# A change to a kernel

A Trainium2 kernel in Tile for eight cores. Each change is traced through the code before it is run; then its result is given, and at the end why.

## The inputs

From the reference program:

~~~python
D_MODEL = 2048
BATCH = 1
SEQ = 256
DEPTH = 2
CHUNK = 64
EPS = 1e-6
NEG_INF = -1e30
RET_HEADS = 8
RET_DK = D_MODEL // 16
RET_DV = D_MODEL // 16
RET_QK = RET_HEADS * RET_DK
RET_WIDTH = RET_HEADS * RET_DV
ROPE_BASE = 10000.0
POOL_WIDTH = D_MODEL - RET_WIDTH
POOL_WINDOWS = (2, 4, 8, 16)
POOL_GROUPS = len(POOL_WINDOWS)
POOL_GROUP_DIM = POOL_WIDTH // POOL_GROUPS
ATTN_HEADS = 32
KV_HEADS = 4
HEAD_DIM = D_MODEL // ATTN_HEADS
WINDOW = 128
WINDOW_CHUNKS = WINDOW // CHUNK
D_FF = 4 * D_MODEL
EVEN_IN = 2 * RET_QK + 2 * RET_WIDTH + POOL_WIDTH
ODD_IN = (ATTN_HEADS + 2 * KV_HEADS) * HEAD_DIM
N_EVEN = (DEPTH + 1) // 2
N_ODD = DEPTH // 2
kernel_name = "hybrid_retention_pool_swa_trunk"
_drawn_inputs = setup_float32
def setup_float32(seed: int = 0) -> dict:
    key = jax.random.key(0)
    ks = jax.random.split(key, 16)
    f32 = jnp.float32
    nrm = lambda k, shape, scale: (jax.random.normal(k, shape, f32) * scale)
    return {
        "x": nrm(ks[0], (BATCH, SEQ, D_MODEL), 1.0),
        "mix_norm": 1.0 + nrm(ks[1], (DEPTH, D_MODEL), 0.05),
        "mlp_norm": 1.0 + nrm(ks[2], (DEPTH, D_MODEL), 0.05),
        "w1": nrm(ks[3], (DEPTH, D_MODEL, D_FF), D_MODEL ** -0.5),
        "w2": nrm(ks[4], (DEPTH, D_FF, D_MODEL), D_FF ** -0.5),
        "rp_w_in": nrm(ks[5], (N_EVEN, D_MODEL, EVEN_IN), D_MODEL ** -0.5),
        "pool_w": nrm(ks[6], (N_EVEN, POOL_GROUPS, POOL_GROUP_DIM, POOL_GROUP_DIM), POOL_GROUP_DIM ** -0.5),
        "pool_scale": 1.0 + nrm(ks[7], (N_EVEN, POOL_WIDTH), 0.1),
        "rp_w_out": nrm(ks[8], (N_EVEN, D_MODEL, D_MODEL), D_MODEL ** -0.5),
        "attn_w_qkv": nrm(ks[9], (N_ODD, D_MODEL, ODD_IN), D_MODEL ** -0.5),
        "attn_b_qkv": nrm(ks[10], (N_ODD, ODD_IN), 0.02),
        "attn_sinks": nrm(ks[11], (N_ODD, ATTN_HEADS), 0.5),
        "attn_w_o": nrm(ks[12], (N_ODD, D_MODEL, D_MODEL), D_MODEL ** -0.5),
        "attn_b_o": nrm(ks[13], (N_ODD, D_MODEL), 0.02),
        "final_norm": 1.0 + nrm(ks[14], (D_MODEL,), 0.05),
    }
def setup_float32(seed=0):
    import zlib
    import numpy as np
    out = dict(_drawn_inputs(seed))
    spreads = {}
    factors = {'attn_b_qkv': 5.333, 'attn_sinks': 8.0, 'attn_b_o': 4.639}
    for name, (base, spread) in spreads.items():
        noise = np.random.default_rng([zlib.crc32(name.encode()), seed]).standard_normal(out[name].shape)
        drawn = base * np.exp(spread * noise) if base else spread * noise
        out[name] = __import__('jax').numpy.asarray(drawn.astype(out[name].dtype))
    for name, factor in factors.items():
        out[name] = (out[name] * factor).astype(out[name].dtype)
    return out
def setup_inputs():
    return {k: jnp.asarray(v).astype(jnp.bfloat16) for k, v in setup_float32(0).items()}
~~~

## The kernel

This version passes the check below.

~~~python
import numpy as np
import ml_dtypes
from concourse import bass, mybir
from concourse.replica_groups import PhysicalAddress, get_dma_mask_from_physical, logical_to_physical_core_id
BF, F32 = mybir.dt.bfloat16, mybir.dt.float32
ALU, ACTF = mybir.AluOpType, mybir.ActivationFunctionType
AX = mybir.AxisListType
PE = mybir.EngineType.PE
G8 = [list(range(8))]
EPS = 1e-6
A8 = ("core_a", "core_b", "hbm")
H8 = ("hbm", "core_a", "core_b")
def input_shard_spec():
    return {
        "x": (None, None, "hbm"),
        "mix_norm": (None, "hbm"),
        "rp_w_in": (None, "hbm", None),
        "w1": (None, None, A8),
        "w2": (None, A8, None),
        "rp_w_out": (None, None, H8),
        "attn_w_o": (None, None, H8),
        "pool_w": (None, ("core_a", "core_b"), None, "hbm"),
        "pool_scale": (None, A8),
        "mlp_norm": (None, H8),
        "final_norm": (H8,),
        "attn_b_o": (None, H8),
        "attn_sinks": (None, A8),
    }
def _tables():
    per = np.zeros((8, 128, 5, 128), np.float64)
    j = np.arange(128)
    for r in range(8):
        g = 1.0 - 2.0 ** (-5.0 - r)
        same = (j[:, None] // 64) <= (j[None, :] // 64)
        per[r, :, 0] = np.where(same, g ** np.abs(j[:, None] - j[None, :]), 0.0) * 128 ** -0.5
        per[r, :, 1] = g ** (128.0 + j[None, :] - j[:, None]) * 128 ** -0.5
        w = (2, 4, 8, 16)[r // 2]
        s, t = np.arange(256)[:, None], np.arange(256)[None, :]
        pm = np.where((s <= t) & (s > t - w), 1.0 / np.minimum(t + 1, w), 0.0) - (s == t)
        per[r, :, 2] = pm[:128, :128]
        per[r, :, 3] = pm[:128, 128:]
        per[r, :, 4] = pm[128:, 128:]
    half = 64
    inv = 10000.0 ** (-np.arange(half) / half)
    ang = np.arange(256)[None, :] * inv[:, None]
    cos = np.concatenate([np.cos(ang), np.cos(ang)], 0)
    sin = np.concatenate([-np.sin(ang), np.sin(ang)], 0)
    com = np.concatenate([np.eye(128), cos, sin], 1)
    return per.astype(ml_dtypes.bfloat16), com.astype(ml_dtypes.bfloat16)
def kernel(tc, ins, outs):
    nc = tc.nc
    out = outs[0]
    per_np, com_np = _tables()
    per_d, com_d = nc.inline_tensor(per_np, "percore_tab"), nc.inline_tensor(com_np, "common_tab")
    pid = nc.sync.partition_id()
    kv, ka, kp = [e.partition_id() % 2 for e in (nc.vector, nc.scalar, nc.tensor)]
    V, S, T, P = nc.vector, nc.scalar, nc.tensor, nc.gpsimd
    with (
        tc.sbuf_pool(name="wt", bufs=1) as wt,
        tc.sbuf_pool(name="sb", bufs=1) as sb,
        tc.psum_pool(name="ps", bufs=1) as ps,
    ):
        def acc():
            return ps.tile([128, 512], F32, name="acc", bufs=5)
        def sm():
            return ps.tile([128, 512], F32, name="sm", bufs=3)
        chain, pend, ev = [], [], [None]
        def sync_dep(a, b, why):
            tc.add_manual_dep(
                a.ins, b.ins.name,
                mybir.DependencyInfo(mybir.DependencyClass.Sync, mybir.DependencyReason.DATA),
                reason=why,
            )
        def load(dst, src, paced=True):
            pend.append((dst, src, paced))
        def flush(n, after=None, small=False):
            first = True
            while pend and (n > 0 or small and not pend[0][2]):
                dst, src, paced = pend.pop(0)
                d = nc.sync.dma_start(out=dst, in_=src)
                if paced:
                    if len(chain) >= 3:
                        sync_dep(d, chain[-3], "pace the weight stream")
                    if after is not None and first:
                        sync_dep(d, after, "let the exchange go first")
                    first = False
                    chain.append(d)
                    n -= 1
        early = wt.tile([128, 4096], BF, name="shared8k_b")
        xin = early[:, 0:2048].rearrange("p (h c) -> p h c", h=2)
        scr = early[:, 2048:4096].bitcast(F32)
        SX = wt.tile([128, 4096], BF, name="Wq")
        com = sb.tile([128, 128 + 512], BF, name="com")
        per = sb.tile([128, 5, 128], BF, name="per")
        vec1 = sb.tile([8, 128], BF, name="vec1")
        vec2 = sb.tile([16, 128], BF, name="vec2")
        bkv_bc = sb.tile([128, 2, 64], BF, name="bkv_bc")
        sk_bc = sb.tile([128, 4], BF, name="sk_bc")
        fg_bc = sb.tile([128, 256], BF, name="fg_bc")
        bo_bc = sb.tile([128, 256], BF, name="bo_bc")
        Win = wt.tile([128, 5, 8, 256], BF, name="shared24k")
        wi = ins["rp_w_in"][0].rearrange("(k p) n -> p k n", p=128)
        load(com[:, 0:128], com_d[:, 0:128], False)
        load(vec1[:], ins["mix_norm"][0].rearrange("(k p) -> k p", p=128), False)
        for h in range(2):
            load(xin[:, h], ins["x"][0, 128 * h:128 * h + 128, :], False)
        half = pid // 2
        for c in (0, 1, 2, 4, 3):
            load(Win[:, c], wi[:, :, bass.ds(1024 * c + half * 256, 256)])
            if c == 4:
                load(com[:, 128:640], com_d[:, 128:640], False)
        load(per[:], per_d[bass.ds(pid, 1)].rearrange("o p a b -> (o p) a b"), False)
        Wpl = wt.tile([128, 2, 128], BF, name="Wpl")
        load(Wpl[:], ins["pool_w"][0, 0].rearrange("(c p) n -> p c n", p=128), False)
        xs = sb.tile([128, 2, 256], BF, name="xs")
        load(xs[:], ins["x"][0, :, bass.ds(half * 256, 256)].rearrange("(h p) c -> p h c", p=128), False)
        load(vec2[0:1], ins["pool_scale"][:, :], False)
        two = lambda ap: ap.rearrange("(m p) -> m p", p=128)
        load(vec2[1:5], ins["mlp_norm"].rearrange("l (m p) -> (l m) p", p=128), False)
        load(vec2[5:7], two(ins["mix_norm"][1, bass.ds(half * 256, 256)]), False)
        load(vec2[7:9], two(ins["attn_b_qkv"][0, bass.ds(pid * 256, 256)]), False)
        Wo0 = wt.tile([128, 16, 256], BF, name="shared8k")
        for c in range(2):
            load(Wo0[:, 8 * c:8 * c + 8], ins["rp_w_out"][0].rearrange("(k p) n -> p k n", p=128)[:, 8 * c:8 * c + 8])
        def load_w1(l, name):
            W = wt.tile([128, 16, 1024], BF, name=name)
            src = ins["w1"][l].rearrange("(k p) n -> p k n", p=128)
            for c in range(4):
                for b in range(2):
                    load(W[:, 8 * b:8 * b + 8, 256 * c:256 * c + 256], src[:, 8 * b:8 * b + 8, 256 * c:256 * c + 256])
            return W
        W1a = load_w1(0, "W1a")
        W2a = wt.tile([128, 8, 2048], BF, name="W2a")
        w2src = [ins["w2"][l].rearrange("(k p) n -> p k n", p=128) for l in range(2)]
        for c in range(8):
            load(W2a[:, c], w2src[0][:, c])
        Wq = wt.tile([128, 16, 256], BF, name="Wq")
        Wkv = wt.tile([128, 2, 16, 64], BF, name="Wkv")
        wq = ins["attn_w_qkv"][0].rearrange("(k p) n -> p k n", p=128)
        load(Wkv[:, 0], wq[:, :, bass.ds(2048 + (pid // 2) * 64, 64)])
        load(Wkv[:, 1], wq[:, :, bass.ds(2304 + (pid // 2) * 64, 64)])
        load(bkv_bc[:, 0], ins["attn_b_qkv"][:, bass.ds(2048 + (pid // 2) * 64, 64)].partition_broadcast(128).rearrange("q o n -> q (o n)"), False)
        load(bkv_bc[:, 1], ins["attn_b_qkv"][:, bass.ds(2304 + (pid // 2) * 64, 64)].partition_broadcast(128).rearrange("q o n -> q (o n)"), False)
        for c in range(2):
            load(Wq[:, 8 * c:8 * c + 8], wq[:, 8 * c:8 * c + 8, bass.ds(pid * 256, 256)])
        load(sk_bc[:], ins["attn_sinks"][:, :].partition_broadcast(128).rearrange("q o n -> q (o n)"), False)
        load(fg_bc[:], ins["final_norm"][:].partition_broadcast(128), False)
        load(bo_bc[:], ins["attn_b_o"][:, :].partition_broadcast(128).rearrange("q o n -> q (o n)"), False)
        Wo1 = wt.tile([128, 16, 256], BF, name="shared8k")
        for c in range(2):
            load(Wo1[:, 8 * c:8 * c + 8], ins["attn_w_o"][0].rearrange("(k p) n -> p k n", p=128)[:, 8 * c:8 * c + 8])
        W1b = load_w1(1, "W1b")
        W2b0 = wt.tile([128, 6, 2048], BF, name="shared24k")
        W2b1 = wt.tile([128, 2, 2048], BF, name="shared8k_b")
        for c in range(8):
            load(W2b0[:, c] if c < 6 else W2b1[:, c - 6], w2src[1][:, c])
        W2 = [lambda k: W2a[:, k], lambda k: W2b0[:, k] if k < 6 else W2b1[:, k - 6]]
        W1 = [W1a, W1b]
        ident = com[:, 0:128]
        cosT, sinT = com[:, 128:384], com[:, 384:640]
        ident_f = sb.tile([128, 128], F32, name="ident_f")
        ones_f = sb.tile([128, 128], F32, name="ones_f")
        ones_b = sb.tile([128, 64], BF, name="ones_b")
        neg = sb.tile([128, 64], BF, name="neg")
        sq_tab = sb.tile([128, 1], F32, name="sq_tab")
        mhalf = sb.tile([128, 1], F32, name="mhalf")
        gain0 = sb.tile([128, 16], F32, name="gain0")
        col = sb.tile([128, 16], F32, name="col")
        skf = sb.tile([128, 4], F32, name="skf")
        kw = [sb.tile([128, 192], BF, name=f"kw{h}") for h in range(2)]
        vs = [sb.tile([128, 64], BF, name=f"vs{h}") for h in range(2)]
        vn = [sb.tile([128, 64], BF, name=f"vn{h}") for h in range(2)]
        EXf = [sb.tile([128, 8, 130], F32, name=f"EX{h}") for h in range(2)]
        EX = [t[:].bitcast(BF) for t in EXf]
        LB = [sb.tile([128, 2048], BF, name=f"LB{h}") for h in range(2)]
        CAT = [t[:].rearrange("p (r a t) -> p r a t", r=8, a=2) for t in LB]
        YR = [[t[:].rearrange("p (s r t) -> p s r t", s=2, r=8)[:, s] for s in range(2)] for t in LB]
        RX = sb.tile([128, 1540], BF, name="RX")
        xres = [sb.tile([128, 256], F32, name=f"xres{h}") for h in range(2)]
        n_sems = 33
        nsem = [0]
        with tc.collective(
            replica_groups=G8,
            shared_outs=[t[:] for t in EXf] + [t[:] for t in LB] + [RX[:]],
            sems=n_sems,
        ) as cc:
            def bcast(dst, src, **kw):
                s = cc.sems[nsem[0]]
                nsem[0] += 1
                inc = cc.remote_dma_broadcast_einops(dst, src, remote_sem=s, **kw)
                cc.wait_inc(s, inc, acquire=[dst])
            def pair_send(pieces):
                slots = []
                for _ in pieces:
                    slots.append(cc.sems[nsem[0]])
                    nsem[0] += 1
                for arm in tc.SwitchCoreId([mybir.EngineType.Pool], n=128):
                    phys = logical_to_physical_core_id(arm.logical ^ 1, arm.node_id_4)
                    to = PhysicalAddress.from_phys(phys, node_id=arm.node_id_4)
                    mask = get_dma_mask_from_physical(arm.pa.phys, phys)
                    for (lo, hi), sl in zip(pieces, slots):
                        cc.remote_dma(RX[:, lo:hi], SX[:, lo:hi], remote_sem=sl, pid=to.pnc, routing_id=to.rid, dma_engine_mask=mask)
                for (lo, hi), sl in zip(pieces, slots):
                    cc.wait_inc(sl, 16, acquire=[RX[:, lo:hi]])
            def adv(g, n=None):
                k = 0
                while n is None or k < n:
                    try:
                        next(g)
                    except StopIteration:
                        return False
                    k += 1
                return True
            def xk(h, k):
                b = k // 2
                return EX[h][:, 2 * (b % 4) + b // 4, 2 + (k % 2) * 128:130 + (k % 2) * 128]
            def x0(h, k):
                return EX[h][:, k // 2, (k % 2) * 128:(k % 2) * 128 + 128]
            def power(dst, src):
                P.tensor_tensor(dst, src, mhalf[:], ALU.pow)
            def stats(ss):
                st = sb.tile([128, 4], F32, name="st", bufs=4)
                V.tensor_scalar(st[:, 3:4], ss, 1.0 / 2048, EPS, ALU.mult, ALU.add)
                V.reciprocal(st[:, 0:1], st[:, 3:4])
                return st
            def stats_rstd(st):
                power(st[:, 1:2], st[:, 3:4])
            def stats_ag(h):
                ss = sb.tile([128, 1], F32, name="ss", bufs=2)
                V.tensor_reduce(ss[:], EXf[h][:, :, 0:130:129], axis=AX.XY, op=ALU.add)
                return stats(ss[:])
            pxs = [None, None]
            def send_prep(h, s):
                if s == 0:
                    pxs[h] = sb.tile([128, 130], F32, name="px", bufs=2)
                sq = sb.tile([128, 128], BF, name="sq", bufs=2)
                S.activation(sq[:], xres[h][:, 128 * s:128 * s + 128], ACTF.Square, accum_out=pxs[h][:, 129 * s:129 * s + 1])
            def send_T(h, s, g0, act=True):
                p = sm()
                T.transpose(p[:, 0:128], xres[h][:, 128 * s:128 * s + 128], ident_f[:])
                dst = pxs[h][:].bitcast(BF)[:, 2 + 128 * s:130 + 128 * s]
                g = col[:, g0 + s:g0 + s + 1]
                if s == 0 and act:
                    S.activation(dst, p[:, 0:128], ACTF.Copy, scale=g)
                else:
                    ev[0] = V.tensor_scalar(dst, p[:, 0:128], g, None, ALU.mult)
            def send_go(h, s=None):
                f = slice(0, 130) if s is None else slice(65 * s, 65 * s + 65)
                bcast(EXf[h][:, :, f], pxs[h][:, f], repeat="R p f -> S p R f")
            def send_piece(h, s, g0):
                send_T(h, s, g0, False)
                send_go(h, s)
            def warm(n, w=512, p=None):
                p = sm() if p is None else p
                for _ in range(n):
                    T.matmul(p[:, 0:w], ident, com[:, 128:640] if w == 512 else ident, start=True, stop=True)
            QK, VV, PG = 0, 512, 772
            def head():
                V.memset(ones_f[:], 1.0)
                V.memset(ones_b[:], 1.0)
                V.memset(neg[:], -1e30)
                P.memset(mhalf[:], -0.5)
                P.memset(vs[0][0:64], 0.0)
                p = sm()
                T.transpose(p[:, 0:4].bitcast(BF), vec1[:], ident[0:8, 0:8])
                V.tensor_copy(gain0[:, 0:8], p[:, 0:4].bitcast(BF))
                V.tensor_copy(ident_f[:], ident)
            st0 = [None, None]
            def xT(h):
                p = acc()
                pb = p[:].bitcast(BF)
                for i in range(8):
                    T.transpose(pb[:, 128 * i:128 * i + 128], xin[:, h, 128 * i:128 * i + 128], ident)
                n = 2 + h
                V.tensor_tensor(
                    EX[h][:, 0:n, 0:256].rearrange("p a (b t) -> p a b t", b=2),
                    pb[:, 0:256 * n].rearrange("p (a b t) -> p a b t", a=n, b=2),
                    gain0[:, 0:2 * n].rearrange("p (a b) -> p a b", a=n).unsqueeze(3).broadcast_to([128, n, 2, 128]),
                    ALU.mult,
                )
                for i in range(2 * n, 8):
                    S.activation(x0(h, i), pb[:, 128 * i:128 * i + 128], ACTF.Copy, scale=gain0[:, i:i + 1])
            def ss_col(t, h):
                return t[:, VV + 256 + 2 * h:VV + 258 + 2 * h].bitcast(F32)
            def xsq(h):
                junk = sb.tile([128, 8, 128], BF, name="ys", bufs=2)
                S.activation(junk[:].rearrange("p a t -> p (a t)"), xin[:, h], ACTF.Square, accum_out=ss_col(SX, h))
            def xstats():
                for h in range(2):
                    ss = sb.tile([128, 1], F32, name="ss", bufs=2)
                    V.tensor_tensor(ss[:], ss_col(SX, h), ss_col(RX, h), ALU.add)
                    st0[h] = stats(ss[:])
                    stats_rstd(st0[h])
            def xstats_half(h):
                V.tensor_scalar(st0[h][:, 2:3], st0[h][:, 1:2], 0.5, None, ALU.mult)
            def cols():
                p = sm()
                pb = p[:, 0:16].bitcast(BF)
                T.transpose(pb[:, 0:9], vec2[0:9], ident[0:9, 0:9])
                V.tensor_copy(col[:, 0:9], pb[:, 0:9])
            qkp, vp, pgp = [None, None], [None], [None, None]
            kr, vv, pp, rts = [None, None], [None, None], [None, None], [None, None]
            def head_ds(k, own):
                return bass.ds(k * 128 if own else 128 - k * 128, 128)
            def part(p, c, n, k, own):
                return p[:, c:c + 256 * n].rearrange("p (n m) -> p n m", n=n)[:, :, head_ds(k, own)]
            def m0_qk(h, s):
                if s == 0:
                    qkp[h] = acc()
                for m in range(2):
                    for k in range(8):
                        c = 256 * s + 128 * m
                        T.matmul(qkp[h][:, c:c + 128], Win[:, s, k, 128 * m:128 * m + 128], x0(h, k),
                                 start=(s + m + k == 0), stop=(k == 7), skip_group_check=True)
                if s == 1:
                    S.copy(SX[:, QK + 256 * h:QK + 256 * h + 256].rearrange("p (s t) -> p s t", s=2), part(qkp[h], 0, 2, ka, False))
            def m0_v(h):
                if h == 0:
                    vp[0] = acc()
                p = vp[0]
                for k in range(8):
                    T.matmul(p[:, 256 * h:256 * h + 256], x0(h, k), Win[:, 2, k],
                             start=(h + k == 0), stop=(k == 7), skip_group_check=True)
                if h == 1:
                    ev[0] = S.copy(SX[:, VV:VV + 256].rearrange("p (h t) -> p h t", h=2), part(p, 0, 2, ka, False))
            def m0_p(h):
                p = pgp[h] = acc()
                for k in range(8):
                    T.matmul(p[:, 0:256], x0(h, k), Win[:, 4, k], start=(k == 0), stop=(k == 7), skip_group_check=True)
            def m0_g(h):
                p = pgp[h]
                for k in range(8):
                    T.matmul(p[:, 256:512], x0(h, k), Win[:, 3, k], start=False, stop=(k == 7), skip_group_check=True)
                c = PG + 384 * h
                S.copy(SX[:, c:c + 256], p[:, 0:256])
                ev[0] = S.copy(SX[:, c + 256:c + 384], part(p, 256, 1, ka, False)[:, 0])
            def plus(dst, c, n=128):
                T.matmul(dst, ident, RX[:, c:c + n], start=False, stop=True, skip_group_check=True)
            def qk_sum(h):
                for s in range(2):
                    plus(part(qkp[h], 256 * s, 1, kp, True)[:, 0], QK + 256 * h + 128 * s)
            def m0_rope(h):
                z = part(qkp[h], 0, 2, kv, True)
                a = sb.tile([128, 2, 128], F32, name="f3", bufs=1)
                b = scr[:, 256 * h:256 * h + 256].rearrange("p (s t) -> p s t", s=2)
                tk = slice(128 * h, 128 * h + 128)
                c = cosT[:, tk].unsqueeze(1).broadcast_to([128, 2, 128])
                V.tensor_tensor(a[:], z, c, ALU.mult)
                for lo, hi in ((0, 64), (64, 0)):
                    V.tensor_tensor(
                        b[lo:lo + 64], z[hi:hi + 64],
                        sinT[lo:lo + 64, tk].unsqueeze(1).broadcast_to([64, 2, 128]), ALU.mult)
                r = sb.tile([128, 2, 128], BF, name="qkr", bufs=2)
                V.tensor_tensor(r[:], a[:], b, ALU.add)
                kr[h] = r
            def m0_vsum():
                for h in range(2):
                    plus(part(vp[0], 256 * h, 1, kp, True)[:, 0], VV + 128 * h)
                v = sb.tile([128, 2, 128], BF, name="v0", bufs=1)
                S.copy(v[:], part(vp[0], 0, 2, ka, True))
                vv[0], vv[1] = v[:, 0], v[:, 1]
            def m0_pg(h):
                c = PG + 384 * h
                p = pgp[h]
                plus(part(p, 256, 1, kp, True)[:, 0], c + 256)
                plus(p[:, 0:256], c, 256)
                g = part(p, 256, 1, ka, True)[:, 0]
                pt = sb.tile([128, 256], BF, name="pt", bufs=2)
                S.activation(pt[:], p[:, 0:256], ACTF.Copy, scale=st0[h][:, 1:2])
                pp[h] = pt
                th = sb.tile([128, 128], F32, name="th", bufs=2)
                S.activation(th[:], g, ACTF.Tanh, scale=st0[h][:, 2:3])
                ths[h] = th
            def m0_gate(h):
                gt = sb.tile([128, 128], F32, name="gt", bufs=2)
                V.scalar_tensor_tensor(gt[:], ths[h][:], 1.0, part(pgp[h], 256, 1, kv, True)[:, 0], ALU.add, ALU.mult)
                rt = sb.tile([128, 128], BF, name="rt", bufs=2)
                V.tensor_tensor(rt[:], ons[h][:], gt[:], ALU.mult)
                rts[h] = rt
            avo, mvs, ths = [None, None], [None, None], [None, None]
            cps, ons, dTs = [None, None], [None, None], [None, None]
            def m0_score(h):
                srcs = [(0, 0)] if h == 0 else [(0, 1), (1, 0)]
                p = sm()
                for n, (j, blk) in enumerate(srcs):
                    T.matmul(p[:, 128 * n:128 * n + 128], kr[j][:, 1], kr[h][:, 0], start=True, stop=True)
                sT = []
                for n, (j, blk) in enumerate(srcs):
                    s = sb.tile([128, 128], BF, name="sT", bufs=3)
                    V.scalar_tensor_tensor(s[:], p[:, 128 * n:128 * n + 128], st0[j][:, 0:1], per[:, blk], ALU.mult, ALU.mult)
                    sT.append((s, j))
                return sT
            def m0_av(h, sT):
                st = st0[h]
                o = sm()
                avo[h] = o
                for n, (s, j) in enumerate(sT):
                    T.matmul(o[:, 0:128], s[:], vv[j], start=(n == 0), stop=(n == len(sT) - 1))
                bs = sb.tile([128, 8], F32, name="bs", bufs=2)
                mv = sb.tile([128, 4], F32, name="mv", bufs=2)
                V.bn_stats(bs[:, 0:6], o[:, 0:128])
                V.bn_aggr(mv[:, 0:2], bs[:, 0:6])
                V.tensor_scalar(mv[:, 2:3], mv[:, 1:2], st[:, 0:1], EPS, ALU.mult, ALU.add)
                power(mv[:, 3:4], mv[:, 2:3])
                mvs[h] = mv
            def m0_norm(h):
                st, mv, o = st0[h], mvs[h], avo[h]
                V.tensor_scalar(mv[:, 2:3], mv[:, 3:4], st[:, 0:1], 0.5, ALU.mult, ALU.mult)
                on = sb.tile([128, 128], F32, name="on", bufs=2)
                V.scalar_tensor_tensor(mv[:, 3:4], mv[:, 0:1], -1.0, mv[:, 2:3], ALU.mult, ALU.mult)
                S.activation(on[:], o[:, 0:128], ACTF.Identity, scale=mv[:, 2:3], bias=mv[:, 3:4])
                ons[h] = on
            def m0_diff(h):
                d = sm()
                psrc = [(0, 0)] if h == 0 else [(0, 1), (1, 2)]
                for c in range(2):
                    for n, (j, blk) in enumerate(psrc):
                        T.matmul(d[:, 128 * c:128 * c + 128], pp[j][:, 128 * c:128 * c + 128], per[:, 2 + blk],
                                 start=(n == 0), stop=(n == len(psrc) - 1))
                dT = sb.tile([128, 2, 128], BF, name="dT", bufs=2)
                S.copy(dT[:], d[:, 0:256].rearrange("p (c t) -> p c t", c=2))
                dTs[h] = dT
            def m0_y(h):
                y = sm()
                for c in range(2):
                    T.matmul(y[:, 0:128], Wpl[:, c], dTs[h][:, c], start=(c == 0), stop=(c == 1))
                S.activation(cps[h][:, 1], y[:, 0:128], ACTF.Copy, scale=col[:, 0:1])
            def m0_fin(h):
                cps[h] = sb.tile([128, 2, 128], BF, name="cp", bufs=2)
                t = sm()
                tb = t[:, 0:64].bitcast(BF)
                T.transpose(tb, rts[h][:], ident)
                ev[0] = V.tensor_copy(cps[h][:, 0], tb)
            def m0_go(h):
                bcast(CAT[h], cps[h][:], repeat="R p a t -> S p R a t")
            def out_proj(h, W, kidx, first):
                p = acc()
                for R in range(8):
                    for s in range(2):
                        T.matmul(p[:, 0:256], CAT[h][:, R, s], W[:, kidx(R, s)],
                                 start=(R == 0 and s == 0), stop=(R == 7 and s == 1))
                    if R % 2:
                        yield
                for s in range(2):
                    c = slice(128 * s, 128 * s + 128)
                    V.tensor_tensor(xres[h][:, c], p[:, c], xs[:, h, c] if first else xres[h][:, c], ALU.add)
                    send_prep(h, s)
            def out_send(h, W, kidx, first, g0):
                for c in range(2):
                    p = acc()
                    cs = slice(128 * c, 128 * c + 128)
                    for R in range(8):
                        for s in range(2):
                            T.matmul(p[:, 0:128], CAT[h][:, R, s], W[:, kidx(R, s), cs],
                                     start=(R == 0 and s == 0), stop=(R == 7 and s == 1))
                        if c == 1 and R == 3:
                            send_piece(h, 0, g0)
                    V.tensor_tensor(xres[h][:, cs], p[:, 0:128], xs[:, h, cs] if first else xres[h][:, cs], ALU.add)
                    send_prep(h, c)
            uT = [None, None]
            mst = [None, None]
            def mlp_up(h, l, early=False):
                u = sb.tile([128, 8, 128], BF, name="uT", bufs=2)
                uT[h] = u
                for g in range(4):
                    p = acc()
                    if early and g == 0:
                        for s in range(2):
                            for f in range(2):
                                for k in range(s, 16, 2):
                                    T.matmul(p[:, 128 * f:128 * f + 128], W1[l][:, k, 128 * f:128 * f + 128], xk(h, k),
                                             start=(s + f + k == 0), stop=(k == 15), skip_group_check=True)
                                if s + f < 2:
                                    yield
                    for f in range(0 if early and g == 0 else 2):
                        ff = 2 * g + f
                        for k in range(16):
                            T.matmul(p[:, 128 * f:128 * f + 128], W1[l][:, k, 128 * ff:128 * ff + 128], xk(h, k),
                                     start=(k == 0), stop=(k == 15))
                            if k == 7:
                                yield
                        if f == 0:
                            yield
                    r = sb.tile([128, 256], BF, name="relu", bufs=2)
                    S.activation(r[:], p[:, 0:256], ACTF.Relu)
                    rv = r[:].rearrange("p (a t) -> p a t", a=2)
                    V.tensor_tensor(u[:, 2 * g:2 * g + 2], rv, rv, ALU.mult)
                    if g == 0:
                        mst[h] = stats_ag(h)
                    yield
            def w2v(l, k, s, g):
                return W2[l](k).rearrange("p (h j s c) -> p s j h c", h=2, j=4, s=2)[:, s, 2 * g:2 * g + 2]
            def evac(ys, g, p, act=False, by=None):
                src, dst = p[:].rearrange("p (a t) -> p a t", a=4), ys[:, 4 * g:4 * g + 4]
                if g == 0 or act:
                    ev[0] = S.copy(dst, src) if by is None else S.activation(dst, src, ACTF.Copy, scale=by)
                else:
                    ev[0] = V.tensor_copy(dst, src) if by is None else V.tensor_scalar(dst, src, by, None, ALU.mult)
            def pair_mm(h, l, s, pt):
                for k in range(8):
                    for g in range(2):
                        T.matmul(pt[g][:], uT[h][:, k], w2v(l, k, s, g), start=(k == 0), stop=(k == 7))
                    if k < 7:
                        yield
            def down(h, l, act=False):
                by = mst[h][:, 0:1] if l else None
                for s in range(2):
                    ys = sb.tile([128, 8, 128], BF, name="ys", bufs=2)
                    if not act:
                        pt = [acc(), acc()]
                        yield from pair_mm(h, l, s, pt)
                        for g in range(2):
                            evac(ys, g, pt[g], by=by)
                    else:
                        for g in range(2):
                            p = acc()
                            for k in range(8):
                                T.matmul(p[:], uT[h][:, k], w2v(l, k, s, g), start=(k == 0), stop=(k == 7))
                                if k in (1, 3, 5):
                                    yield
                            evac(ys, g, p, True, by)
                            if g == 0:
                                yield
                    bcast(YR[h][s], ys[:], rearrange="R p S t -> S p R t")
                    yield
            def down_k(h, l):
                pt = [[acc() for g in range(2)] for s in range(2)]
                for k in range(8):
                    for s in range(2):
                        for g in range(2):
                            T.matmul(pt[s][g][:], uT[h][:, k], w2v(l, k, s, g), start=(k == 0), stop=(k == 7))
                    if k < 7:
                        yield
                for s in range(2):
                    ys = sb.tile([128, 8, 128], BF, name="ys", bufs=2)
                    for g in range(2):
                        evac(ys, g, pt[s][g])
                    bcast(YR[h][s], ys[:], rearrange="R p S t -> S p R t")
                yield
            def mlp_acc(h, c, yr, pe):
                n = c.stop - c.start
                if pe:
                    y = sm()[:, 0:n]
                    for R in range(8):
                        T.matmul(y, ident, yr[:, R], start=(R == 0), stop=(R == 7))
                else:
                    y = sb.tile([128, n], F32, name="ysum", bufs=2)[:]
                    V.tensor_reduce(y, yr.rearrange("p r t -> p t r"), axis=AX.X, op=ALU.add)
                V.scalar_tensor_tensor(xres[h][:, c], y, mst[h][:, 0:1], xres[h][:, c], ALU.mult, ALU.add)
            def mlp_sum(h, s, pe=False):
                mlp_acc(h, slice(128 * s, 128 * s + 128), YR[h][s], pe)
                send_prep(h, s)
            qs = [None, None]
            def mix1_in(h):
                st = stats_ag(h)
                stats_rstd(st)
                dg = sb.tile([128, 128], F32, name="dg", bufs=2)
                V.tensor_scalar(dg[:], ident, st[:, 1:2], None, ALU.mult)
                pv, pm = acc(), [acc(), acc()]
                q = sb.tile([128, 2, 128], BF, name="q1", bufs=2)
                qs[h] = q
                for s in range(2):
                    for k in range(s, 16, 2):
                        T.matmul(pv[:, 0:128].rearrange("p (a t) -> p a t", a=2), xk(h, k), Wkv[:, :, k], start=(k == 0), stop=(k == 15))
                    for m in range(2):
                        for k in range(s, 16, 2):
                            T.matmul(pm[m][:, 0:128], Wq[:, k, 128 * m:128 * m + 128], xk(h, k), start=(k == 0), stop=(k == 15))
                        if s == 1 and m == 0:
                            rp = sm()
                            T.matmul(rp[:, 0:128], ones_f[:], dg[:], start=True, stop=True)
                    if s == 0:
                        yield
                rb = sb.tile([128, 128], F32, name="rb", bufs=2)
                S.copy(rb[:], rp[:, 0:128])
                kk = sb.tile([128, 2, 64], BF, name="kk", bufs=2)
                V.scalar_tensor_tensor(kk[:], pv[:, 0:64].unsqueeze(1).broadcast_to([128, 2, 64]), st[:, 1:2],
                                       bkv_bc[:, 0].unsqueeze(1).broadcast_to([128, 2, 64]), ALU.mult, ALU.add)
                kT = sm()[:, 0:64].bitcast(BF)
                T.transpose(kT, kk[:].rearrange("p a t -> p (a t)"), ident)
                S.copy(kw[h][:, 64:192], kT)
                if h == 0:
                    P.tensor_copy(kw[1][:, 0:64], kw[0][:, 128:192])
                for m in range(2):
                    z = sb.tile([128, 128], F32, name="z1", bufs=2)
                    V.tensor_tensor(z[:], pm[m][:, 0:128], rb[:], ALU.mult)
                    V.tensor_scalar(q[:, m], z[:], col[:, 7 + m:8 + m], None, ALU.add)
                V.scalar_tensor_tensor(vn[h][:], pv[:, 64:128], st[:, 1:2], bkv_bc[:, 1], ALU.mult, ALU.add)
                S.copy(vs[h][64:128], vn[h][0:64])
                if h == 0:
                    S.copy(vs[1][0:64], vn[0][64:128])
                yield
                V.tensor_tensor(xres[h][:], xres[h][:], bo_bc[:], ALU.add)
            def mix1_core(h):
                q = qs[h]
                sp = [sm(), sm()]
                for par in range(2):
                    for t in range(2):
                        for c in range(2):
                            pb = 64 * par
                            if h == 0 and c == 0:
                                T.matmul(sp[par][0:64, 128 * t:128 * t + 64], ones_b[pb:pb + 64], neg[pb:pb + 64], start=True, stop=True)
                                T.matmul(sp[par][0:64, 128 * t + 64:128 * t + 128], q[pb:pb + 64, t, 0:64],
                                         kw[h][pb:pb + 64, 64:128], start=True, stop=True)
                                continue
                            T.matmul(sp[par][64 * c:64 * c + 64, 128 * t:128 * t + 128], q[pb:pb + 64, t, 64 * c:64 * c + 64],
                                     kw[h][pb:pb + 64, 64 * c:64 * c + 128], start=True, stop=True)
                sv = [sp[par][:, 0:256].rearrange("p (t k) -> p t k", t=2) for par in range(2)]
                mx = sb.tile([128, 2, 2], F32, name="mx", bufs=1)
                nsk = skf[:].rearrange("p (a t) -> p a t", a=2)
                nm = sb.tile([128, 2, 2], F32, name="nm", bufs=1)
                sd = sb.tile([128, 2, 2], F32, name="sd", bufs=1)
                e = sb.tile([128, 2, 2, 128], BF, name="e1", bufs=1)
                den = sb.tile([128, 2, 2], F32, name="den", bufs=1)
                es = sb.tile([128, 2, 2], F32, name="es", bufs=1)
                for par in range(2):
                    V.tensor_reduce(mx[:, par], sv[par], axis=AX.X, op=ALU.max)
                    V.scalar_tensor_tensor(nm[:, par], mx[:, par], -0.125, nsk[:, par], ALU.mult, ALU.min)
                    V.tensor_tensor(sd[:, par], nm[:, par], nsk[:, par], ALU.subtract)
                for par in range(2):
                    for t in range(2):
                        S.activation(e[:, par, t], sv[par][:, t], ACTF.Exp, scale=0.125, bias=nm[:, par, t:t + 1],
                                     accum_out=den[:, par, t:t + 1])
                    S.activation(es[:, par], sd[:, par], ACTF.Exp)
                for par in range(2):
                    V.tensor_tensor(den[:, par], den[:, par], es[:, par], ALU.add)
                    V.reciprocal(den[:, par], den[:, par])
                    for t in range(2):
                        V.tensor_scalar(e[:, par, t], e[:, par, t], den[:, par, t:t + 1], None, ALU.mult)
                yield
                pt = sm()
                ptb = pt[:, 0:256].bitcast(BF).rearrange("p (a t i) -> p a t i", a=2, t=2)
                for par in range(2):
                    for t in range(2):
                        T.transpose(ptb[:, par, t], e[:, par, t], ident)
                    if par == 0:
                        yield
                pT = sb.tile([128, 2, 2, 128], BF, name="pT", bufs=1)
                V.tensor_copy(pT[:, 0], ptb[:, 0])
                S.copy(pT[:, 1], ptb[:, 1])
                yield
                o = sm()
                ov = o[:, 0:256].rearrange("p (t i) -> p t i", t=2)
                for par in range(2):
                    for c in range(2):
                        vw = vs[h] if c == 0 else vn[h]
                        T.matmul(ov[64 * par:64 * par + 64, :, 64 * c:64 * c + 64], vw[:], pT[:, par, :, 64 * c:64 * c + 64],
                                 start=True, stop=True)
                cp = sb.tile([128, 2, 128], BF, name="cp", bufs=2)
                ev[0] = V.tensor_copy(cp[:], ov)
                bcast(CAT[h], cp[:], repeat="R p a t -> S p R a t")
            EXv = [t[:].rearrange("p r f -> p (r f)") for t in EXf]
            fe = lambda buf, w: buf[:, 0:8 * w].rearrange("p (r f) -> p r f", r=8)
            YE = LB[1][:, 1024:1536].rearrange("p (r t) -> p r t", r=8)
            YF = [LB[1][:, 1536 + 256 * e:1792 + 256 * e].rearrange("p (r t) -> p r t", r=8) for e in range(2)]
            FA, FB, FC = fe(EXv[0], 130), fe(EXv[1], 98), fe(RX[:].bitcast(F32), 34)
            cut = [
                [(slice(0, 128), YR[0][0], FA[:, :, 0:65], True), (slice(128, 256), YR[0][1], FA[:, :, 65:130], False)],
                [(slice(0, 128), YR[1][0], FB[:, :, 0:65], True), (slice(128, 192), YE, FB[:, :, 65:98], False),
                 (slice(192, 224), YF[0], FC[:, :, 0:17], True), (slice(224, 256), YF[1], FC[:, :, 17:34], False)],
            ]
            wide = [[(slice(0, 256), FA)], [(slice(0, 192), FB), (slice(192, 256), FC)]]
            def down_last(h, l):
                by = mst[h][:, 0:1]
                for i, (c, yr, _, _) in enumerate(cut[h]):
                    n = c.stop - c.start
                    ys = sb.tile([128, 8, n], BF, name={128: "ys", 64: "e1", 32: "dT"}[n], bufs=1 if n == 64 else 2)
                    if n == 128:
                        pt = [acc(), acc()]
                        yield from pair_mm(h, l, 0, pt)
                        for g in range(2):
                            evac(ys, g, pt[g], by=by)
                    else:
                        p = acc()[:, 0:8 * n]
                        for k in range(8):
                            w = W2[l](k).rearrange("p (h j w) -> p j h w", h=2, j=4)[:, :, :, c]
                            T.matmul(p, uT[h][:, k], w, start=(k == 0), stop=(k == 7))
                            if k in (1, 3, 5):
                                yield
                        S.activation(ys[:], p.rearrange("p (a t) -> p a t", a=8), ACTF.Copy, scale=by)
                    bcast(yr, ys[:], rearrange="R p S t -> S p R t")
                    yield
            def fin_sum(h, i, pe=False):
                c, yr, dst, pre = cut[h][i]
                n = c.stop - c.start
                px = sb.tile([128, n // 2 + 1], F32, name=f"pxf{n}", bufs=2)
                data, ss = (px[:, 1:n // 2 + 1], px[:, 0:1]) if pre else (px[:, 0:n // 2], px[:, n // 2:n // 2 + 1])
                if pe:
                    x = sm()[:, 0:n]
                    T.matmul(x, ident_f[:], xres[h][:, c], start=True, stop=False)
                    for R in range(8):
                        T.matmul(x, ident, yr[:, R], start=False, stop=(R == 7))
                else:
                    y = sb.tile([128, n], F32, name="ysum", bufs=1)
                    V.tensor_reduce(y[:], yr.rearrange("p r t -> p t r"), axis=AX.X, op=ALU.add)
                    x = xres[h][:, c]
                    V.tensor_tensor(x, y[:], x, ALU.add)
                sq = sb.tile([128, n], BF, name="sq", bufs=2)
                S.activation(sq[:], x, ACTF.Square, accum_out=ss)
                V.tensor_tensor(data.bitcast(BF), x, fg_bc[:, c], ALU.mult)
                bcast(dst, px[:], repeat="R p f -> S p R f")
            fin_st = [None, None]
            def fin_ss(h, i):
                _, _, dst, pre = cut[h][i]
                if i == 0:
                    fin_st[h] = sb.tile([128, 8], F32, name="fst", bufs=2)
                st = fin_st[h]
                V.tensor_reduce(st[:, 7:8], dst[:, :, 0 if pre else dst.shape[2] - 1], axis=AX.X, op=ALU.add)
                if i == len(cut[h]) - 1:
                    S.activation(st[:, 6:7], st[:, 7:8], ACTF.Sqrt, scale=1.0 / 2048, bias=st[:, i - 1:i])
                    V.reciprocal(st[:, 5:6], st[:, 6:7])
                else:
                    V.tensor_scalar(st[:, i:i + 1], st[:, 7:8], 1.0 / 2048, EPS if i == 0 else st[:, i - 1:i], ALU.mult, ALU.add)
            def fin_out(h):
                fin_ss(h, len(cut[h]) - 1)
                r = fin_st[h][:, 5:6]
                fo = wt.tile([128, 2048], BF, name="Wq")
                f8 = fo[:].rearrange("p (h j w) -> p j h w", h=2, j=4)
                for kk in range(2):
                    for i, (c, buf) in enumerate(wide[h]):
                        n = c.stop - c.start
                        src = buf[:, :, 1:1 + n // 2].bitcast(BF).rearrange("p (j h) c -> p j h c", h=2)[:, :, kk]
                        if i:
                            S.activation(f8[:, :, kk, c], src, ACTF.Copy, scale=r)
                        else:
                            V.tensor_scalar(f8[:, :, kk, c], src, r, None, ALU.mult)
                    nc.sync.dma_start(out=out[0, 128 * h:128 * h + 128, 1024 * kk:1024 * kk + 1024], in_=fo[:, 1024 * kk:1024 * kk + 1024])
            with tc.manual_schedule(engines={PE, mybir.EngineType.SP, mybir.EngineType.DVE, mybir.EngineType.Activation, mybir.EngineType.Pool}):
                flush(5, small=True)
                head()
                warm(14, 128)
                xT(0)
                xT(1)
                warm(4, 128)
                m0_qk(0, 0)
                m0_qk(1, 0)
                m0_qk(0, 1)
                pair_send([(QK, QK + 256)])
                xsq(0)
                xsq(1)
                m0_qk(1, 1)
                m0_v(0)
                m0_v(1)
                pair_send([(QK + 256, PG)])
                flush(2, ev[0])
                m0_p(0)
                qk_sum(0)
                m0_rope(0)
                m0_g(0)
                pair_send([(PG, PG + 384)])
                flush(1, ev[0])
                m0_p(1)
                xstats()
                sT0 = m0_score(0)
                qk_sum(1)
                m0_vsum()
                m0_rope(1)
                m0_g(1)
                pair_send([(PG + 384, PG + 768)])
                m0_av(0, sT0)
                warm(3, 512, qkp[0])
                sT1 = m0_score(1)
                flush(2, ev[0])
                xstats_half(0)
                xstats_half(1)
                cols()
                m0_pg(0)
                warm(2, 512, qkp[0])
                m0_norm(0)
                m0_gate(0)
                m0_av(1, sT1)
                m0_diff(0)
                warm(3, 512, qkp[0])
                m0_fin(0)
                m0_y(0)
                m0_go(0)
                flush(1, ev[0])
                m0_pg(1)
                m0_norm(1)
                m0_gate(1)
                warm(2, 512, qkp[0])
                m0_diff(1)
                warm(4, 512, qkp[0])
                m0_fin(1)
                m0_y(1)
                m0_go(1)
                flush(1, ev[0])
                warm(3, 512, qkp[1])
                k0 = lambda R, s: 8 * s + R
                out_send(0, Wo0, k0, True, 1)
                warm(2, 512, qkp[1])
                send_piece(0, 1, 1)
                flush(11, ev[0])
                adv(out_proj(1, Wo0, k0, True))
                for s in range(2):
                    send_T(1, s, 1, False)
                send_go(1)
                warm(2)
                a, b = mlp_up(0, 0, True), mlp_up(1, 0)
                adv(a)
                adv(b, 4)
                da = down_k(0, 0)
                adv(da, 6)
                adv(b, 2)
                adv(da)
                flush(2)
                flush(2, ev[0])
                adv(b, 6)
                mlp_sum(0, 0, True)
                mlp_sum(0, 1, True)
                send_piece(0, 0, 5)
                adv(b, 1)
                send_piece(0, 1, 5)
                flush(6, ev[0])
                adv(b)
                db = down(1, 0, True)
                adv(db, 1)
                i0 = mix1_in(0)
                adv(i0)
                adv(db, 2)
                V.tensor_scalar(skf[:].rearrange("p (a t) -> p a t", a=2), sk_bc[:].rearrange("p (t a) -> p a t", a=2), -1.0, None, ALU.mult)
                c0 = mix1_core(0)
                adv(c0, 1)
                adv(db, 4)
                adv(c0, 1)
                adv(db, 1)
                adv(c0, 1)
                adv(db, 1)
                adv(c0)
                flush(2, ev[0])
                adv(db)
                k1 = lambda R, s: 2 * R + s
                out_send(0, Wo1, k1, False, 3)
                mlp_sum(1, 0, True)
                send_piece(0, 1, 3)
                flush(1, ev[0])
                mlp_sum(1, 1, True)
                for s in range(2):
                    send_T(1, s, 5)
                send_go(1)
                flush(8, ev[0])
                warm(2)
                a = mlp_up(0, 1, True)
                adv(a, 8)
                i1 = mix1_in(1)
                adv(i1)
                adv(a, 1)
                c1 = mix1_core(1)
                adv(c1, 1)
                adv(a, 5)
                adv(c1, 1)
                adv(a, 1)
                adv(c1, 1)
                adv(c1)
                flush(100, ev[0])
                S.activation(sq_tab[:], ones_f[:, 0:1], ACTF.Sqrt)
                adv(a)
                da = down(0, 1)
                adv(da, 7)
                adv(out_proj(1, Wo1, k1, False))
                adv(da, 1)
                for s in range(2):
                    send_T(1, s, 3, False)
                send_go(1)
                adv(da)
                b = mlp_up(1, 1)
                adv(b, 4)
                fin_sum(0, 0)
                adv(b, 4)
                fin_sum(0, 1)
                adv(b)
                db = down_last(1, 1)
                fin_ss(0, 0)
                adv(db, 2)
                fin_out(0)
                adv(db)
                fin_sum(1, 0)
                fin_sum(1, 1, True)
                fin_sum(1, 2, True)
                fin_sum(1, 3, True)
                for i in range(3):
                    fin_ss(1, i)
                fin_out(1)
~~~

## The check

Each version is built for the chip and then run in the instruction-level simulator with its race detector on. The run must end, and the outputs must be finite and agree with the reference within bounds. A version can fail by a data race, a semaphore race, a deadlock, NaN or inf, wrong values, a read of memory that it has not written, or a refusal by the build. The simulator fills memory that was never written with NaN and refuses most reads of bytes that still belong to an earlier tile. Tile gives a tile its slot at its first write; tiles of one tag take their slots in the order in which the code first writes them, while other ready work may be reordered; a deadlock over slots is found when the kernel is built.

## Change 1, to the kernel above

~~~diff
--- before.py
+++ after.py
@@ -741,7 +741,7 @@
                 m0_v(0)
                 m0_v(1)
                 pair_send([(QK + 256, PG)])
-                flush(2, ev[0])
+                flush(1, ev[0])
                 m0_p(0)
                 qk_sum(0)
                 m0_rope(0)
@@ -783,7 +783,7 @@
                 m0_fin(1)
                 m0_y(1)
                 m0_go(1)
-                flush(1, ev[0])
+                flush(2, ev[0])
                 warm(3, 512, qkp[1])
                 k0 = lambda R, s: 8 * s + R
                 out_send(0, Wo0, k0, True, 1)
@@ -840,7 +840,7 @@
                 flush(8, ev[0])
                 warm(2)
                 a = mlp_up(0, 1, True)
-                adv(a, 8)
+                adv(a, 6)
                 i1 = mix1_in(1)
                 adv(i1)
                 adv(a, 1)
@@ -850,6 +850,7 @@
                 adv(c1, 1)
                 adv(a, 1)
                 adv(c1, 1)
+                adv(a, 1)
                 adv(c1)
                 flush(100, ev[0])
                 S.activation(sq_tab[:], ones_f[:, 0:1], ACTF.Sqrt)
~~~

### Trace

1. The diff, hunk by hunk.
 - After `pair_send([(QK + 256, PG])`-style exchange two: `flush(2, ev[0])` becomes `flush(1, ev[0])`. It touches `pend`, `chain` and the SP queue.
 - After `m0_go(1)`: `flush(1, ev[0])` becomes `flush(2, ev[0])`. It touches the same objects.
 - `adv(a, 8)` becomes `adv(a, 6)` before `mix1_in(1)`. It touches PE, ACT and DVE order, PSUM tag `acc` (5 slots), and `relu` and `uT`.
 - A new `adv(a, 1)` goes before the last `adv(c1)`. It touches the same tags, beside `sm`.

2. Which load leaves at each flush? `flush(5, small=True)` takes the five `Win` blocks, then the unpaced loads `per`, `Wpl`, `xs` and `vec2`, and stops at `Wo0`.
 - Before, the next counts were 2, 1, 2, 1, 1, 11. They issued Wo0 0-1; W1a 0; 1-2; 3; 4; then 5-7 and W2a 0-7.
 - After, the counts are 1, 1, 2, 1, 2, 11. They issue Wo0 0; Wo0 1; W1a 0-1; W1a 2; W1a 3-4; then the same eleven.
 - Both sum to 7 before `flush(11, ev[0])`, so every later flush takes the same loads.

3. Is `Wo0` read before its second half is loaded? The half with k 8..15 is issued by the flush after `pair_send([(PG, PG + 384)])`. Its first reader is `out_send(0, Wo0, k0, True, 1)`, with `8 * s + R`, well below that line. The tile dependency makes the matmul wait. This closes.

4. Can the new pacing edges close a cycle? Wo0 1 waits on `chain[-3]` and on the `S.copy` in `m0_g(0)`, which needs `Win`, `EX` and `kp`/`ka` slices but nothing from `Wo0`. W1a 3 waits on the `V.tensor_copy` in `m0_fin(1)`, and W1a 4 carries only the chain edge. Each target is emitted earlier, and neither of the two copies needs `Wo0` or W1a. `W1a` has a tag of its own, so it takes over no earlier tile's slot. No cycle.

5. Yields of `mlp_up(0, 1, True)`. In g=0 the condition `s + f < 2` yields at (0,0), (0,1) and (1,0), making 1-3, and the end of g yields 4. In g=1 there is f=0 k=7 (5), after f=0 (6), f=1 k=7 (7), end (8). g=2 gives 9-12 and g=3 gives 13-16.
 - Before: stops at 8, 9, 14, 15, then the remainder.
 - After: stops at 6, 7, 12, 13, 14, then the remainder.
 Bare `adv(a)` still drains it before `da = down(0, 1)`, so all of `uT[0]` is written.

6. Does an open `acc` tile run the tag out of slots? At stop 6 the g=1 tile is live, with f=0 finished and f=1 unwritten. `mix1_in(1)` then takes `pv` and two `pm`, which makes four live of five. The tiles in order are g0, g1, pv, pm0, pm1, g2, g3. The slots for pv, pm0 and pm1 come from tiles before g1 whose readers are already emitted, namely the two `out_send` tiles and older. g2 takes a slot released by g0's `S.activation(r[:]...Relu)`, emitted before stop 4. For g3, the readers of pv, pm0 and pm1 are emitted in `mix1_in(1)`, and g1's Relu in `adv(a, 5)`, all before g2 begins. Every release precedes its reuse in emission order, so no cycle forms.

7. Does the split g=1 lose sums? f=0 has ended at k=15 before stop 6. f=1 opens with `start=(k == 0)` on columns 128:256 of the same bank. The Trainium skill's PSUM page says that such a start clears bits and not data, so f=0's finished sums stay. The matmuls of `mix1_in` and `mix1_core` in between go to other tiles, hence other banks, so the pause at k=7 leaves f=1's bits set.

8. The new `adv(a, 1)` runs 13 to 14: g=3, f=0, k=8..15, matmuls only. The neighbours on PE are the par=1 transposes into an `sm` tile and the `o` matmuls into another. `mlp_up` takes no `sm`, and `ev[0]` is not touched by it, so `flush(100, ev[0])` still waits on the `cp` copy.

9. Is the order of `st`/`ss` tiles altered? `mst[h] = stats_ag(h)` runs before yield 4, still ahead of `mix1_in(1)`. `relu` has two slots, and each `V.tensor_tensor(u[...], rv, rv, ...)` is emitted before the reuse. W1b is fully issued by `flush(8, ev[0])` before `mlp_up(0, 1, True)`.

10. Could a peer's send overwrite memory still read? `CAT[1]` from `mix1_core(1)` lands in `LB[1]`, whose readers `mlp_sum(1, ·)` precede the `send_go(1)` that every core's `mix1_in(1)` awaits. `EXf[0]` is overwritten by `fin_sum(0, 0)`, which needs every core's `down(0, 1)`, hence the whole of its `mlp_up(0, 1)`. Collective order on Pool and `nsem` are unchanged.

11. Forecast: a pass. The riskiest change is holding g=1's `acc` tile across `mix1_in(1)`; `ps.tile([128, 512], F32, name="acc", bufs=5)` closes it with four live tiles. The loads merely move between flushes that all precede their readers.

Verdict before the run: it passes the check (chance of passing: 96 in 100).

### Result

The version passed the check.

## Why change 1 passed

A near version read memory that it had not written, or went out of bounds:

~~~text
concourse.bass_interp.WorkerFailure: Worker process crashed during simulation: 1 (exit code 1), 2 (exit code 1), 3 (exit code 1), 4 (exit code 1), 5 (exit code 1), 6 (exit code 1), 7 (exit code 1), 8 (exit code 1)
Worker 1 raised RuntimeError: Attempt to read data for sbuf tensor W2a_126 (id: 21) accessed memory that's uninitialized
(The other workers' errors are in this exception's `raised`, and on stderr.)
~~~

From that version to this one:

~~~diff
--- before.py
+++ after.py
@@ -784,5 +784,5 @@
                 m0_y(1)
                 m0_go(1)
-                flush(1, ev[0])
+                flush(2, ev[0])
                 warm(3, 512, qkp[1])
                 k0 = lambda R, s: 8 * s + R
@@ -841,5 +841,5 @@
                 warm(2)
                 a = mlp_up(0, 1, True)
-                adv(a, 8)
+                adv(a, 6)
                 i1 = mix1_in(1)
                 adv(i1)
@@ -851,4 +851,5 @@
                 adv(a, 1)
                 adv(c1, 1)
+                adv(a, 1)
                 adv(c1)
                 flush(100, ev[0])
~~~

The easiest place to break is the total of paced loads issued by `flush(11, ev[0])`. `W2a` is the last block of that group: 5 `Win` blocks, then 2 `Wo0`, 8 `W1a` and 8 `W2a`, so 18 loads follow `flush(5, small=True)`. This version's flushes issue 1+1+2+1+2+11 = 18. `W2a[:, 7]` is therefore the last load of `flush(11, ev[0])`, ahead of its reader: `adv(da)` runs k=7 of `down_k(0, 0)`, and the next `flush(2)` stands below it.

The near version still has `flush(1, ev[0])` after `m0_go(1)`. Its total is 17, so `W2a[:, 7]` goes out at the `flush(2)` written after `adv(da)`. The matmul of k=7 is then emitted before any write of those bytes, and Tile has no earlier write to order it behind. Its message names `W2a_126` as uninitialized; it gives no column, but by the counts `W2a[:, 7]` is the only block of `W2a` not loaded above its reader. `flush(2, ev[0])` restores the missing load.

The rule comes from the code, with the message confirming it: a load must be written before its first reader, and each flush count moves every later load. The change to `acc` order is sound as well, since at most four of the five slots are held when `mix1_in(1)` takes its three tiles.

On a chip. No chip run of this version is shown, and a pass in the simulator leaves that open.

The trace in hindsight. The forecast was right. Step 2 decided it: the old and new counts both sum to 7 before `flush(11, ev[0])`, so later flushes take the same loads, including the final `W2a` block. The recounts hold: 18 loads in all, the yields of `mlp_up` at 4, 8, 12 and 16, stops at 6, 7, 12, 13, 14, and four live `acc` tiles.

What the trace left unsaid is that this total has no slack: W2a's last block is the eleventh load of the eleven, and one load fewer puts it after its reader. Step 11 ranks the held `acc` tile as the riskiest, while the near version's run shows the flush total to be the fragile place. The result settles the slot order and the pacing edges for the simulator.

To carry over. When flush counts on a shared load queue are moved, sum them up to each reader of the last loads, and check that the load a reader needs is still issued above it in the code.
